# A change to a kernel

A Trainium2 kernel in raw Bass. Each change is traced through the code before it is run; then its result is given, and at the end why.

## The inputs

From the reference program:

~~~python
D_MODEL = 1024
BATCH = 1
SEQ = 512
DEPTH = 1
CHUNK = 64
Q_BLOCK = 128
ROPE_THETA = 500000.0
EPS = 1e-6
NEG = -1e30
MLA_HEADS = 8
MLA_Q_LORA = 384
MLA_KV_LORA = 256
MLA_NOPE = 64
MLA_ROPE = 32
MLA_V = 64
DSA_HEADS = 8
DSA_HEAD_DIM = 64
DSA_ROT = DSA_HEAD_DIM // 4
IDX_HEADS = 8
IDX_DIM = 64
IDX_ROT = IDX_DIM // 4
DSA_TOPK_MAX = 256
N_GROUPS = 8
EXPERTS_PER_GROUP = 4
N_EXPERTS = N_GROUPS * EXPERTS_PER_GROUP
EXPERT_FF = 256
TOPK_IN_GROUP = 2
IN_SIZES = (
    MLA_Q_LORA,
    MLA_KV_LORA,
    MLA_ROPE,
    DSA_HEADS * DSA_HEAD_DIM,
    DSA_HEADS * DSA_HEAD_DIM,
    DSA_HEADS * DSA_HEAD_DIM,
    IDX_HEADS * IDX_DIM,
    IDX_DIM,
    IDX_HEADS,
    D_MODEL,
    D_MODEL,
)
IN_WIDTH = sum(IN_SIZES)
N_META = 16
CONV_WIDTH = D_MODEL
CONV_KERNEL = 31
RWKV_HEAD = 64
RWKV_HEADS = D_MODEL // RWKV_HEAD
RWKV_WIDTH = RWKV_HEADS * RWKV_HEAD
DECAY_LORA = 64
ICLR_LORA = 64
GATE_LORA = 160
D_FF = 2816
FFN_KERNEL = 3
ALPHA = (2.0 * DEPTH) ** 0.25
def setup_inputs(seed=0):
    out = dict(first_inputs(seed))
    for name, value in second_inputs(seed + 1).items():
        if name != "x":
            out[name + "_2"] = value
    return out
def setup_inputs(seed=0):
    import zlib
    import numpy as np
    out = dict(_drawn_inputs(seed))
    spreads = {}
    factors = {'mla_q_norm_g': 2.944, 'b_router_group': 2.857, 'b_router_expert': 3.609}
    for name, (base, spread) in spreads.items():
        noise = np.random.default_rng([zlib.crc32(name.encode()), seed]).standard_normal(out[name].shape)
        drawn = base * np.exp(spread * noise) if base else spread * noise
        out[name] = __import__('jax').numpy.asarray(drawn.astype(out[name].dtype))
    for name, factor in factors.items():
        out[name] = (out[name] * factor).astype(out[name].dtype)
    return out
~~~

## The kernel

This version passes the check below. Parts that the changes do not touch are left out, as marked.

~~~python
import itertools
from contextlib import ExitStack
import numpy as np
import concourse.bass as bass
from concourse import mybir
F32 = mybir.dt.float32
F32R = mybir.dt.float32r
ALU = mybir.AluOpType
ACT = mybir.ActivationFunctionType
AX = mybir.AxisListType.X
P = 128
D = 1024
KD = D // P
T1 = 512
META = 16
# ... lines 16 to 23 left out
HEADS = 8
NOPE, ROPE_D = 64, 32
HD = 64
# ... lines 27 to 59 left out
PCOL, _n = {}, 0
for _name, _c in PARAM_COLS:
    PCOL[_name] = _n
    _n += _c
N_PARAMS = _n
# ... lines 65 to 76 left out
C1, N1 = offsets(CONST1)
C2, N2 = offsets(CONST2)
EPS_RMS, EPS_LN, EPS_GN = 0, 1, 2
# ... lines 80 to 117 left out
    c2 = np.zeros((P, N2), f)
# ... lines 119 to 196 left out
    c0, c1, c2 = shape_constants()
# ... lines 198 to 208 left out
def program(nc, x_t, slabs, moe_slabs, params_d, router_bias, const0, const1, const2, meta_rows, final_row, out):
    top = ExitStack()
    with top:
        count = [0]
        first_sems = []
        def sem(name, first=None):
            count[0] += 1
            if first is None:
                return top.enter_context(nc.semaphore(name))
            first_sems.append(nc.alloc_semaphore(name=name))
            return first_sems[-1]
        def sbt(ctx, name, shape, dt=F32):
            return ctx.enter_context(nc.sbuf_tensor(name, shape, dt))
# ... lines 222 to 228 left out
        acc = [top.enter_context(nc.psum_tensor(f"acc{j}", [P, 2, 512], F32)) for j in range(4)]
        ring = [sbt(top, f"ring{j}", [P, 1024]) for j in range(RING)]
        par = sbt(top, "par", [P, N_PARAMS])
# ... lines 232 to 235 left out
        def link(e, eng, ins):
            c = chains[e]
            c[1] += 1
            ins.then_inc(c[0], 1)
            eng.wait_ge(c[0], c[1])
        def k0(name, n=P, at=0):
            return c0[:, C0[name] + at:C0[name] + at + n]
        def pcol(name, k, rows=P):
            return par[0:rows, PCOL[name] + k:PCOL[name] + k + 1]
        def A(j, t, rows=P, r0=0):
# ... lines 246 to 253 left out
        def load_slabs(sp, name=None):
# ... lines 255 to 280 left out
        class Weights:
# ... lines 282 to 302 left out
            def pool(self, pool, n):
# ... lines 304 to 307 left out
                at = split_rank[n] % self.depth
# ... lines 309 to 329 left out
        class Operand:
# ... lines 331 to 340 left out
            def act(self, act, first=0, end=None):
                for k in range(first, end or self.kt):
# ... lines 343 to 345 left out
                    scaling, func, gain, bias = self.finish
# ... lines 347 to 394 left out
        def pe_tiles(pe, w, name, kt, nt, x, t, ready, freed, rows=P, first=0, slots=4, then=None, ahead=None, mid=None, prior=None, lead=0):
# ... lines 396 to 409 left out
            for i in range(lead, nt):
# ... lines 411 to 420 left out
                for k in range(kt):
# ... lines 422 to 424 left out
                    n, at = SLAB0[name] + b // 8, b % 8 * P
# ... lines 426 to 451 left out
        def normalize(tag, src, dst, kt, t, mean, gain, bias=None, eps=EPS_RMS, func=None, sent=None, left=None, enter=None, split=None):
            centre = bias is not None
            summed, centred, squared, sq_used, rooted, scaled = norm_sems
# ... lines 455 to 458 left out
            with ExitStack() as ctx:
                sq = [sbt(ctx, f"{tag}_sq{i}", [P, t]) for i in range(4)]
                std = sbt(ctx, tag + "_std", [P, t])
                rstd = left or sbt(ctx, tag + "_rstd", [P, t])
                with block() as b:
# ... lines 464 to 489 left out
                    def _(act):
# ... lines 491 to 505 left out
                        nc.scalar.activation(fold(std[:, :], t), A(1, t), ACT.Sqrt,
                                             bias=k0("eps", 1, eps)).then_inc(rooted, 1)
                        if split and enter:
                            split[0].act(act, split[0].ahead(split[1])[1])
                        if centre and not left:
                            for k in range(kt):
                                wait(act, scaled, k + 1)
                                ins = nc.scalar.activation(dst(k), dst(k), func or ACT.Identity, scale=gain(k),
                                                           bias=bias(k))
# ... lines 515 to 548 left out
        class RunningNorm:
# ... lines 550 to 569 left out
                    mm = nc.tensor.matmul(acc[3][:, s, 0:hi - lo], k0("mean1024"), self.S[:, lo:hi], start=True, stop=True)
# ... lines 571 to 573 left out
                    mm = nc.tensor.matmul(acc[0][0:self.W, bank, c:c + 1], left[:, self.chunk(c)], k0("mean1024", 1),
                                          start=first and c == 0, stop=not first and c == self.n - 1)
                return mm
            def pe_spread(self, j, diag):
                for c in range(self.n):
                    s, at = self.off(c)
                    mm = nc.tensor.matmul(acc[j][:, s, at:at + self.W], k0("mean1024")[0:self.W, :],
                                          diag[0:self.W, self.chunk(c)], start=True, stop=True)
                return mm
            def pe_end(self, pe):
# ... lines 584 to 589 left out
                self.wait(pe, "squared", 8)
                self.pe_total(1, self.sq[3], False).then_inc(running["totalled"], 1)
# ... lines 592 to 595 left out
            def dve_tile(self, dve, i, evicted):
                tt, stt = nc.vector.tensor_tensor, nc.vector.scalar_tensor_tensor
                x, t, S, Q, sq = self.x, self.t, self.S, self.Q, self.sq
                def centre(k):
                    stt(out=fold(x(k), t), in0=A(3, t), scalar=-4.0, in1=fold(x(k), t), op0=ALU.mult,
                        op1=ALU.add).then_inc(running["centred"], 1)
                def add(k):
                    self.wait(dve, "centred", k + 1)
# ... lines 604 to 619 left out
                if i == 4:
                    add(4)
                    self.wait(dve, "squared", 2)
                    tt(Q, sq[0], sq[1], ALU.add).then_inc(running["q_used"], 2)
                for k in {4: (2, 3), 5: (4,), 6: (5, 6)}.get(i, ()):
                    if k == 4:
                        add(5)
                    if k == 5:
                        self.wait(dve, "centred", 7)
                        tt(S, S, x(6), ALU.add).then_inc(running["s_done"], 1)
                    self.wait(dve, "squared", k + 1)
                    self.wait(dve, "q_used", k)
                    tt(Q, Q, sq[k % 4], ALU.add).then_inc(running["q_used"], 1)
            def dve_end(self, dve):
                tt, ts, W, n = nc.vector.tensor_tensor, nc.vector.tensor_scalar, self.W, self.n
                mean, mm, var, std, rstd = (x[0:W, 0:n] for x in self.small[0:5])
                def diagonal(to, col):
                    for c in range(n):
                        ins = ts(to[0:W, self.chunk(c)], k0("ident")[0:W, 0:W], col[:, c:c + 1], float(D), ALU.mult, ALU.mult)
# ... lines 639 to 642 left out
                link("dve", dve, tt(mm, mean, mean, ALU.mult))
# ... lines 644 to 646 left out
                self.wait(dve, "rooted", 1)
                link("dve", dve, nc.vector.reciprocal(rstd, std))
# ... lines 649 to 659 left out
            def act_table(self, act):
                nc.scalar.activation(self.small[5][:, 0:1], k0("eps", 1, self.eps), ACT.Sqrt)
            def act_tile(self, act, i):
                for k in range(4) if i == 3 else range(i, i + 1) if i > 3 else ():
                    self.wait(act, "centred", k + 1)
                    if k >= 4:
                        self.wait(act, "q_used", k - 3)
                    nc.scalar.activation(self.sq[k % 4], self.x(k), ACT.Square).then_inc(running["squared"], 1)
            def act_end(self, act):
                W, n = self.W, self.n
                self.wait(act, "var_made", 1)
# ... lines 671 to 679 stand in the diff
                def k1(name, n=P, at=0):
                    return c1[:, C1[name] + at:C1[name] + at + n]
                h = sbt(c1x, "h", [P, KD, T1])
                c0_here = sem("c0_here", True)
                x_here = [sem(f"x_here{k}", True) for k in range(KD)]
                def load(sp):
                    sp.dma_start(c0[:, :], const0).then_inc(c0_here, 16)
                    for k in range(KD):
                        sp.dma_start(xt[:, k, :], x_t[:, k, :]).then_inc(x_here[k], 16)
                    sp.dma_start(par[:, :], params_d).then_inc(loaded, 16)
                    load_slabs(sp)
                    sp.dma_start(c1[:, :], const1).then_inc(c1_here, 16)
                    sp.wait_ge(loaded, 16)
                def arrived(eng, k):
                    if k == 0:
                        eng.wait_ge(c0_here, 16)
                    eng.wait_ge(x_here[k], 16)
                c1_here = sem("c1_here", True)
                with ExitStack() as mix:
                    mix_rstd = sbt(mix, "mix_rstd", [P, T1])
                    in_ctx = ExitStack()
                    in_w = Weights(in_ctx, "in", side="right")
# ... lines 702 to 732 stand in the diff
                def _(sp):
                    for t in range(4):
                        sp.dma_start(x[t][:, :], moe_d[t * P:(t + 1) * P, :]).then_inc(came[t], 16)
                    sp.dma_start(c2[:, :], const2).then_inc(const2_in, 16)
                    for t in range(4):
                        sp.wait_ge(came[t], 16)
                    sp.wait_ge(const2_in, 16)
                @b.gpsimd
                def _(pool):
                    nc.clear_and_free_semaphores(first_sems)
                    for n in first_slabs:
# ... lines 744 to 776 stand in the diff
                        nc.scalar.activation(one(root, t), one(var, t), ACT.Sqrt, scale=1.0 / D, bias=one(ease, t)).then_inc(rooted, 1)
                    for t in range(4):
                        act.wait_ge(added, t + 1)
                        if t:
                            act.wait_ge(squared, t)
                        nc.scalar.activation(spare[0][:, :], x[t][:, :], ACT.Square, accum_out=one(sq, t)).then_inc(squared, 1)
# ... lines 783 to 785 left out
                        nc.scalar.activation(spare[1][:, :], y[t][:, :], ACT.Square, bias=one(minus, t), accum_out=one(var, t)).then_inc(centred, 1)
                    rooted_variance(3)
                @b.vector
# ... lines 789 to 801 stand in the diff
                        v.tensor_tensor(x[t][:, :], x[t][:, :], x1[:, t, :], ALU.add).then_inc(added, 1)
                        dve.wait_ge(added, t + 1)
                        L(v.tensor_tensor_reduce(y[t][:, :], x[t][:, :], gain, 1.0, 0.0, ALU.mult, ALU.add, one(total, t)))
                        v.tensor_scalar(one(minus, t), one(total, t), -1.0 / D, None, ALU.mult).then_inc(gained, 1)
                    def easing(t):
                        dve.wait_ge(squared, t + 1)
                        v.tensor_scalar(one(ease, t), one(sq, t), EPS_OF_LN / D, EPS_OF_LN * EPS_OF_RMS, ALU.mult, ALU.add).then_inc(eased, 1)
                    def normal(t):
                        dve.wait_ge(rooted, t + 1)
                        L(v.reciprocal(one(root, t), one(root, t)))
                        dve.wait_ge(gained, t + 1)
                        v.tensor_scalar(y[t][:, :], y[t][:, :], one(minus, t), one(root, t), ALU.add, ALU.mult).then_inc(normed, 1)
                    for t in range(4):
                        scaled(t)
                        easing(t)
# ... lines 817 to 823 stand in the diff
            qi_at = here()
            qi, ki = sbt(att, "qi", [P, 4, T1]), sbt(att, "ki", [P, T1])
            vb = sbt(att, "vb", [P, 4, 512])
            wi = sbt(att, "wi", [P, 4, HEADS])
            gb = sbt(att, "gb", [P, KD, T1])
            cc_at = here()
            cc = sbt(att, "cc", [P, 5, T1])
            kr = sbt(att, "kr", [P, T1])
            sel = [None] + [sbt(att, f"sel{i}", [P, (i + 1) * P]) for i in range(1, 4)]
            ga = h
            def rotated(dve, swapped, sined, cosed, roped, i, x, kind, prod):
# ... lines 835 to 837 left out
                nc.vector.tensor_tensor(prod[i % 2][0:rows, :], prod[i % 2][0:rows, :],
                                        k1("sin96" if kind else "sin64", T1)[0:rows, :], ALU.mult).then_inc(sined, 1)
                nc.vector.tensor_tensor(x, x, k1("cos96" if kind else "cos64", T1)[0:rows, :], ALU.mult).then_inc(cosed, 1)
# ... lines 841 to 846 left out
            FIRST_ROPE, KR = 5, 10
            NT = len(dests)
            with ExitStack() as px:
                px.enter_context(in_ctx)
                hx = Operand(px, "in", KD, T1)
                hx.start(lambda k: h[:, k, :], (lambda k: nc.vector.scalar_tensor_tensor(
                    out=h[:, k, :], in0=xt[:, k, :], scalar=pcol("norm_mix_g", k), in1=mix_rstd[:, :], op0=ALU.mult,
# ... lines 854 to 859 left out
                with block() as b:
                    sq = lambda i: gb[:, i % 4, :]
# ... lines 862 to 864 left out
                    def _(pe):
                        def late(i):
                            if i == 0:
                                pe.wait_ge(c1_here, 16)
                            if i < FIRST_ROPE:
                                pe.wait_ge(c_sq, i + 1)
                                n, mat, k, kt = (2, "mean384", i, 3) if i < 3 else (3, "mean256", i - 3, 2)
                                nc.tensor.matmul(acc[n][:, 1, :], k1(mat), sq(i), start=(k == 0), stop=(k == kt - 1)).then_inc(c_summed, 1)
# ... lines 873 to 903 left out
                    def _(act):
# ... lines 905 to 908 left out
                        def take(i):
                            act.wait_ge(tile_ready, i + 1)
                            rows = 96 if i == KR else P
                            nc.scalar.activation(dests[i], acc[i % 4][0:rows, 0, :], ACT.Copy,
                                                 scale=-HD ** -0.5 if KR < i <= KR + 4 else 1.0).then_inc(tile_out, 1)
# ... lines 914 to 921 left out
                            if i == KR + 4:
                                act.wait_ge(wi_ready, 1)
                                nc.scalar.activation(wi[:, :, :], acc[0][:, 1, 0:32].rearrange("p (t n) -> p t n", t=4), ACT.Copy,
                                                     scale=HEADS ** -0.5)
# ... lines 926 to 931 left out
                    def _(dve):
                        hx.dve(dve)
                        dve.wait_ge(c1_here, 16)
                        for i in range(NT - FIRST_ROPE):
                            dve.wait_ge(tile_out, FIRST_ROPE + i + 1)
                            rotated(dve, swapped, sined, cosed, roped, i, dests[FIRST_ROPE + i], FIRST_ROPE + i == KR, prod)
                            if i == 5:
# ... lines 939 to 942 left out
                                for k in range(5):
                                    gain = pcol("mla_q_norm_g", k) if k < 3 else pcol("mla_kv_norm_g", k - 3)
# ... lines 945 to 956 left out
                with ExitStack() as ix, block() as b:
# ... lines 958 to 977 left out
                    def _(act):
                        def relus(which):
                            for u in which:
# ... lines 981 to 984 left out
                                nc.scalar.activation(rel[u % 8][:, 0:nk], acc[u % 4][:, 1, 0:nk], ACT.Relu,
                                                     scale=HD ** -0.5).then_inc(logit_out, 1)
# ... lines 987 to 997 left out
                    def _(dve):
                        for u, (qt, hd) in enumerate(units):
# ... lines 1000 to 1004 left out
                            else:
                                dve.wait_ge(rel_used, u)
                                ins = nc.vector.scalar_tensor_tensor(out=s[:, :], in0=rel[u % 8][:, 0:nk], scalar=wt,
# ... lines 1008 to 1029 left out
            with ExitStack() as ux, block() as b:
# ... lines 1031 to 1046 left out
                def _(act):
                    for i in range(16):
                        act.wait_ge(up_ready, i + 1)
                        d, rows, scale = (qa, 96, -(NOPE + ROPE_D) ** -0.5) if i < 8 else (ka, 64, 1.0)
                        nc.scalar.activation(d[0:rows, i % 8, :], acc[i % 4][0:rows, 0, :], ACT.Copy, scale=scale).then_inc(up_out, 1)
                    for tok in range(4):
                        act.wait_ge(va_ready, tok + 1)
                        nc.scalar.activation(va[:, tok, :], acc[tok][:, 0, :], ACT.Copy)
# ... lines 1055 to 1060 left out
                def _(pool):
                    for hd in range(HEADS):
                        link("pool", pool, nc.gpsimd.tensor_copy(ka[64:96, hd, :], kr[64:96, :]))
# ... lines 1064 to 1066 left out
            split_at = lambda n, hi_at, lo_at: Split(*(nc.alloc_sbuf_tensor_at(f"{n}_x{half}", [P, 4, T1], F32R, offset=at)
                                                       for half, at in (("hi", hi_at), ("lo", lo_at))))
            oa, ob = split_at("oa", cc_at, tables_at), split_at("ob", qi_at, va_at)
            causal = lambda qt: k1("causal", (qt + 1) * P, T1 - (qt + 1) * P)
            w = Weights(mix, "wo", 2, side="right")
# ... lines 1072 to 1076 left out
            late.close()
            oy_ready, oy_out, y_sum = sem("oy_ready", True), sem("oy_out", True), sem("y_sum", True)
            xo_ready, xo_out = sem("xo_ready", True), sem("xo_out", True)
            gained, squared, tallied = sem("xo_gained", True), sem("xo_squared", True), sem("xo_tallied", True)
# ... lines 1081 to 1086 stand in the diff
                    def tally(k):
                        o = PCOL["router"] + 40 * k
# ... lines 1089 to 1098 stand in the diff
                    pe_tiles(pe, w, "w_out", KD, KD, yx, T1, xo_ready, xo_out, then=behind, prior=(oy_out, 16))
                    tally(6)
                    tally(7)
                @b.scalar
                def _(act):
# ... lines 1104 to 1108 left out
                    for j, slab in enumerate(slab_range("w_o_b") + w.ahead("w_out")):
                        w.act(act, slab)
                        while n < min(2 * j - 3, KD):
                            summed(n)
# ... lines 1113 to 1118 stand in the diff
                        if i >= 4:
                            act.wait_ge(tallied, i - 3)
                        nc.scalar.activation(sq[i % 4][:, :], xt[:, i, :], ACT.Square).then_inc(squared, 1)
                    tile_loop(act, w, [("w_out", KD, 8)], take)
                @b.vector
                def _(dve):
# ... lines 1125 to 1130 stand in the diff
                        nc.vector.tensor_tensor(d[:, i % 8, :], acc[i % 4][:, 0, :], g[:, i % 8, :],
                                                ALU.mult).then_inc(oy_out, 1)
                        if i >= 9:
                            both(i - 9)
                        if i >= 12:
                            yx.low(dve, i - 12)
# ... lines 1137 to 1151 stand in the diff
            s_ready, s_out, probs, scaled, pt_ready, pt_out, o_ready, o_hi, o_lo = attend_sems
            pairs = [(kind, qt, i) for kind in kinds for qt in range(4) for i in range(HEADS // 2)]
            NP = len(pairs)
            two = range(2)
# ... lines 1156 to 1167 stand in the diff
                    def scores(p):
                        (q, key, v, bias, o), qt, i = pairs[p]
                        if p >= 2:
                            pe.wait_ge(s_out, 2 * p - 2)
                        for h_ in two:
                            nc.tensor.matmul(sbank(p, h_), q(2 * i + h_, qt * P, (qt + 1) * P), key(2 * i + h_, keys(p)),
                                             start=True, stop=True).then_inc(s_ready, 1)
                    def turn(p):
                        for h_ in two:
                            pe.wait_ge(scaled, 2 * p + h_ + 1)
                            if p >= 1:
                                pe.wait_ge(pt_out, 2 * p + h_ - 1)
                            for kt in range(pairs[p][1] + 1):
                                mm = nc.tensor.transpose(acc[2][:, h_, kt * P:(kt + 1) * P],
                                                         scr(p, h_)[:, kt * P:(kt + 1) * P], k0("ident"))
                            mm.then_inc(pt_ready, 1)
                    def values(p):
                        (q, key, v, bias, o), qt, i = pairs[p]
# ... lines 1186 to 1188 left out
                        for kt in range(qt + 1):
                            for h_ in two:
                                hd = 2 * i + h_
                                mm = nc.tensor.matmul(obank(p)[64 * h_:64 * h_ + 64, :], v[:, kt, hd * 64:hd * 64 + 64],
                                                      pt[h_][:, kt * P:(kt + 1) * P], start=(kt == 0), stop=(kt == qt))
# ... lines 1194 to 1196 left out
                    for p in range(NP + 1):
                        if p + 2 < NP:
# ... lines 1199 to 1201 left out
                        if p < NP:
                            turn(p)
                @b.vector
                def _(dve):
                    def add_bias(p):
                        bias = pairs[p][0][3]
                        for h_ in two:
                            dve.wait_ge(s_ready, 2 * p + h_ + 1)
                            if p >= 3:
                                dve.wait_ge(pt_ready, 2 * (p - 3) + h_ + 1)
                            nc.vector.tensor_tensor_reduce(scr(p, h_), sbank(p, h_), bias(pairs[p][1]), 1.0, 3e38,
                                                           ALU.add, ALU.min, one(mn, p, h_)).then_inc(s_out, 1)
                    def normal(p):
                        for h_ in two:
                            dve.wait_ge(probs, 2 * p + h_ + 1)
                            link("dve", dve, nc.vector.reciprocal(one(ri, p, h_), one(rs, p, h_)))
                            nc.vector.tensor_scalar(scr(p, h_), scr(p, h_), one(ri, p, h_), None, ALU.mult).then_inc(scaled, 1)
# ... lines 1219 to 1233 left out
                def _(act):
                    def exps(p):
                        for h_ in two:
                            act.wait_ge(s_out, 2 * p + h_ + 1)
                            nc.scalar.activation(scr(p, h_), scr(p, h_), ACT.Exp, bias=one(mn, p, h_),
                                                 scale=-1.0, accum_out=one(rs, p, h_)).then_inc(probs, 1)
                    def evacuate(p):
                        for h_ in two:
                            act.wait_ge(pt_ready, 2 * p + h_ + 1)
                            if p >= 1:
                                act.wait_ge(o_ready, p)
                            nc.scalar.activation(pt[h_][:, 0:keys(p)], acc[2][:, h_, 0:keys(p)], ACT.Copy).then_inc(pt_out, 1)
                    def high(p):
                        act.wait_ge(o_ready, p + 1)
                        nc.scalar.activation(to(p, pairs[p][0][4].hi), obank(p), ACT.Copy).then_inc(o_hi, 1)
# ... lines 1249 to 1263 left out
        def route(xt, x1, h, k1, h_tok, comb, rank, passes):
            biased, hot_made, ranked = sem("rt_biased", True), sem("rt_hot", True), sem("rt_ranked", True)
            shifted, exped, paired, exped2 = sem("rt_shifted", True), sem("rt_exped", True), sem("rt_paired", True), sem("rt_exped2", True)
            turned, parted, kept = sem("rt_turned", True), sem("rt_parted", True), sem("rt_rows_kept", True)
            x_turned, x_parted = sem("rt_x_turned", True), sem("rt_x_parted", True)
            with ExitStack() as rx, block() as b:
# ... lines 1270 to 1278 left out
                rstd, dummy = sbt(rx, "rt_rstd", [P, 4]), sbt(rx, "rt_dummy", [P, 2])
                cleared, lgt_made, lg_turned = sem("rt_cleared", True), sem("rt_lgt_made", True), sem("rt_lg_turned", True)
                rooted, inverted = sem("rt_rooted", True), sem("rt_inverted", True)
# ... lines 1282 to 1300 left out
                        mm = nc.tensor.transpose(by_token[:, tok, :], lgt[:, tok * P:(tok + 1) * P], k0("ident")[0:96, 0:96])
# ... lines 1302 to 1313 left out
                            nc.tensor.matmul(acc[3][:, 1, 8 * tok:8 * tok + 8], k1("before" if t == tok else "ones"),
                                             hot[:, t, :], start=(t == 0), stop=(t == tok))
# ... lines 1316 to 1329 left out
                def _(dve):
                    v = nc.vector
                    L = lambda ins: link("dve", dve, ins)
# ... lines 1333 to 1343 left out
                    def first_best(x, top, n, rev, tmp, best, signal=None):
# ... lines 1345 to 1348 left out
                        ins = v.tensor_tensor(best, tmp, bc(9, n), ALU.is_equal)
# ... lines 1350 to 1485 left out
                            mm = nc.tensor.transpose(bank(5 + k // 4)[:, k % 4 * P:k % 4 * P + P], rows[:, k * P:(k + 1) * P], k0("ident"))
# ... lines 1487 to 1508 left out
                                mm = nc.tensor.transpose(bank(4)[:, f * P:(f + 1) * P], hid[e % 2][:, f * P:(f + 1) * P], k0("ident"))
# ... lines 1510 to 1723 left out
        def convolution_and_keys(cx, w, cp, cv, cv_at, v_at, a_at, wa, xg, h, r, k, v, a, wc, k2, last_y):
# ... lines 1725 to 1737 left out
            meta_hi, full_made = sem("h_meta_hi"), [sem("h_full_even"), sem("h_full_odd")]
# ... lines 1739 to 1757 left out
            with ExitStack() as nx, block() as b:
# ... lines 1759 to 1931 left out
                def _(dve):
# ... lines 1933 to 1939 left out
                        nc.vector.tensor_scalar(h[:, q, META:], from_turned(q), pcol("ln_in_g", q), pcol("ln_in_b", q),
                                                ALU.mult, ALU.add).then_inc(full_made[0], 1)
                    def conv(n):
# ... lines 1943 to 1949 left out
                        else:
                            d = fold(cv[:, q, :], T2) if j == TAPS - 1 else csum(q)
                            ins = nc.vector.scalar_tensor_tensor(out=d, in0=x, scalar=tap(q, j), in1=csum(q),
# ... lines 1953 to 2058 left out
                def _(pool):
# ... lines 2060 to 2067 left out
                    nc.gpsimd.tensor_copy(own[:, :, :], k0("ident")[0:16, 0:16].unsqueeze(2).to_broadcast([16, 16, 64])).then_inc(owned, 1)
# ... lines 2069 to 2075 left out
                    for q in range(1, 8):
                        pool.wait_ge(squared, q + 1)
                        ins = nc.gpsimd.tensor_tensor(total_sq, sq(0) if q == 1 else total_sq, sq(q), ALU.add)
# ... lines 2079 to 2106 left out
        def recurrence(r, k, v, kk, a, o, wc, k2, kk_r, last_y):
# ... lines 2108 to 2211 left out
            with ExitStack() as nx, block() as b:
# ... lines 2213 to 2216 left out
                X = unit("X")
# ... lines 2218 to 2227 left out
                S = [sbt(nx, f"S{i}", [P, 8, 64]) for i in range(3)]
# ... lines 2229 to 2372 left out
                                mm = nc.tensor.transpose(rows, x, k0("ident"))
# ... lines 2374 to 2756 left out
        def group_norm_and_gate(xt, r, k, v, o, xg, k2, h, w):
            squared, varred, rooted = (sem("gn_" + n) for n in ("squared", "varred", "rooted"))
            inverted, spread, scaled, shifted = (sem("gn_" + n) for n in ("inverted", "spread", "scaled", "shifted"))
            prod_made, bonus, bonus_read = (sem("gn_" + n) for n in ("prod", "bonus", "bonus_read"))
            added, g_ready, gated, sig = (sem("gn_" + n) for n in ("added", "g_ready", "gated", "sig"))
            with ExitStack() as nx, block() as b:
                sq = [xt[:, 2 * i:2 * i + 2, :].rearrange("p a t -> p (a t)")[:, 0:T3] for i in range(4)]
# ... lines 2764 to 2812 left out
                def _(act):
# ... lines 2814 to 2819 left out
                    nc.scalar.activation(fold(root[:, :], T3), A(2, T3, 16), ACT.Sqrt,
                                         bias=k0("eps", 1, EPS_GN)[0:16, :]).then_inc(rooted, 1)
                    for n in w.ahead("gate_b"):
                        w.act(act, n)
                    for i in range(8):
                        act.wait_ge(scaled, i + 1)
                        nc.scalar.activation(o[:, i, O3:], o[:, i, O3:], ACT.Identity, scale=pcol("lnx_g", i),
                                             bias=pcol("lnx_b", i)).then_inc(shifted, 1)
# ... lines 2828 to 2854 left out
                    nc.gpsimd.tensor_copy(own[:, :, :], k0("ident")[0:16, 0:16].unsqueeze(2).to_broadcast([16, 16, 64])).then_inc(owned, 1)
# ... lines 2856 to 2868 left out
        def merge(h, y, gb, o, w, fw):
# ... lines 2870 to 2873 left out
            with ExitStack() as px, block() as b:
# ... lines 2875 to 2896 left out
                def _(act):
                    w.begin(act, ["gate_b"], hx)
                    def take(i):
                        if i < 8:
                            act.wait_ge(g_ready, i + 1)
                            nc.scalar.activation(fold(gb[:, i, O3:], T3), A(i % 4, T3), ACT.Sigmoid,
                                                 bias=pcol("b_gate", 8 + i)).then_inc(g_out, 1)
# ... lines 2904 to 2948 left out
        def ffn(h, free_at, spare_at, ln1, w, w_at):
            up_ready, up_read, tapped, silued, hid_made = (sem("ff_" + n) for n in ("up_ready", "up_read", "tapped", "silued", "hid"))
            dn_ready, dn_out, stored = sem("ff_dn_ready"), sem("ff_dn_out"), sem("out_stored")
            with ExitStack() as fx:
# ... lines 2953 to 2959 left out
                spare = [free_at + 2 * 4096 + 4 * T1 * i for i in range(4)] + spare_at + [
# ... lines 2961 to 2966 left out
                with ExitStack() as ux, block() as b:
# ... lines 2968 to 2992 left out
                    def _(act):
# ... lines 2994 to 3026 left out
                        nc.scalar.activation(mean2[:, :], acc[1][:, 0, :], ACT.Copy).then_inc(mean2_here, 1)
                        for k in range(8):
                            act.wait_ge(scaled2, k + 1)
                            nc.scalar.activation(on(k), on(k), ACT.Identity, scale=pcol("ln2_g", k),
                                                 bias=pcol("ln2_b", k)).then_inc(out_made, 1)
                    @b.vector
                    def _(dve):
# ... lines 3034 to 3056 left out
                        for i in range(8):
                            dve.wait_ge(dn_ready, i + 1)
                            nc.vector.scalar_tensor_tensor(out=h[:, i, META:], in0=h[:, i, META:], scalar=ALPHA,
# ... lines 3060 to 3089 left out
                    def _(sp):
                        load_slabs(sp, "ffn_down")
                        for k in range(8):
                            sp.wait_ge(out_made, k + 1)
                            sp.dma_start(out[:, k, :], on(k)).then_inc(stored, 16)
# ... lines 3095 to 3102 stand in the diff
                c2 = sbt(second, "c2", [P, N2])
                x2 = x2r[:, 0, :, :]
# ... lines 3105 to 3111 stand in the diff
    import numpy as _np
    import concourse.bacc as _bacc
    from concourse.bass_utils import run_bass_kernel_spmd as _run
    nc = _bacc.Bacc("TRN2", target_bir_lowering=False, num_devices=1)
# ... lines 3116 to 3122 left out
    return _np.ascontiguousarray(_np.asarray(got).transpose(2, 1, 0).reshape(1, T1, D))
~~~

## The check

Each version is built for the chip and then run in the instruction-level simulator with its race detector on. The run must end, and the outputs must be finite and agree with the reference within bounds. A version can fail by a data race, a semaphore race, a deadlock, NaN or inf, wrong values, a read of memory that it has not written, or a refusal by the build. The simulator fills memory that was never written with NaN and refuses most reads of bytes that still belong to an earlier tile.

## Change 1, to the kernel above

~~~diff
--- before.py
+++ after.py
@@ -671,9 +671,9 @@
                 nc.scalar.activation(self.small[3][0:W, 0:n], self.small[2][0:W, 0:n], ACT.Sqrt,
                                      bias=k0("eps", 1, self.eps)[0:W, :]).then_inc(running["rooted"], 1)
         loaded, h_turned = sem("inputs_loaded"), sem("h_turned")
-        gain_in, meta_in = sem("ent_gain_in"), sem("ent_meta_in")
+        gain_in = sem("ent_gain_in")
         v_back = [sem("v_back_first"), sem("v_back_rest")]
-        def first_block(first, xt):
+        def first_block(first, xt, meta_t):
             with ExitStack() as c1x:
                 c1_at = -(-nc.sbuf_base // 32) * 32
                 c1 = sbt(c1x, "c1", [P, N1])
@@ -702,31 +702,28 @@
                     normalize("mix", lambda k: xt[:, k, :], lambda k: h[:, k, :], KD, T1, k0("mean1024"),
                               None, left=mix_rstd, enter=(load, arrived), split=(in_w, "c_q"))
                     with ExitStack() as att:
-                        attention_part(att, mix, xt, h, k1, mix_rstd, c1_here, in_ctx, in_w, c1_at + 4 * C1["cos64"])
+                        attention_part(att, mix, xt, h, k1, mix_rstd, meta_t, c1_here, in_ctx, in_w, c1_at + 4 * C1["cos64"])
                 x1 = first.enter_context(nc.sbuf_tensor("x1_tok", [P, 4, D], F32, side="right"))
-                gain, xm = xt[:, 0:2, :].rearrange("p a t -> p (a t)"), xt[0:META, 2:4, :].rearrange("p a t -> p (a t)")
+                gain = xt[:, 0:2, :].rearrange("p a t -> p (a t)")
                 def for_seam(sp):
                     sp.dma_start(gain, final_row.to_broadcast([P, D])).then_inc(gain_in, 16)
-                    sp.dma_start(xm, meta_rows).then_inc(meta_in, 16)
                 with ExitStack() as mx:
                     experts(mx, xt, x1, h, k1, for_seam)
-            return x1, gain, xm
-        def enter_second(x1, gain, xm, h, c2, turned, w, at):
+            return x1, gain
+        def enter_second(x1, gain, meta_t, h, c2, turned, w, at):
             const2_in = sem("const2_in")
             first_slabs = w.ahead("conv_in")
             came = [sem(f"ent_rows_in{t}") for t in range(4)]
             added, gained, squared, centred, eased, rooted, normed = (sem("ent_" + n) for n in (
                 "added", "gained", "squared", "centred", "eased", "rooted", "normed"))
-            m_squared, m_centred, m_rooted, m_normed, m_turned, m_out = (sem("ent_meta_" + n) for n in (
-                "squared", "centred", "rooted", "normed", "turned", "out"))
             bank = lambda i: acc[i // 2][:, i % 2, :]
             with ExitStack() as ex, block() as b:
                 rows = lambda n: nc.alloc_sbuf_tensor_at(n, [P, D], F32, offset=at + 4 * D * next(place))
                 place = itertools.count()
                 x, y = [rows(f"ent_x{t}") for t in range(4)], [rows(f"ent_y{t}") for t in range(4)]
-                spare, spare_m = [rows(f"ent_spare{i}") for i in range(2)], rows("ent_spare_meta")[0:META, :]
+                spare = [rows(f"ent_spare{i}") for i in range(2)]
                 total, minus, sq, var, ease, root = (sbt(ex, "ent_" + n, [P, 4]) for n in ("total", "minus", "sq", "var", "ease", "root"))
-                of_meta, dummy = sbt(ex, "ent_of_meta", [META, 4]), sbt(ex, "ent_dummy", [P, 1])
+                dummy = sbt(ex, "ent_dummy", [P, 1])
                 EPS_OF_LN, EPS_OF_RMS = 1e-5, 1e-6
                 one = lambda y, t: y[:, t:t + 1]
                 @b.sync
@@ -744,33 +741,18 @@
                         w.pool(pool, n)
                 @b.tensor
                 def _(pe):
-                    pe.wait_ge(m_normed, 1)
-                    for k in range(KD):
-                        mm = nc.tensor.transpose(bank(7)[:, META * k:META * k + META], xm[:, k * P:(k + 1) * P],
-                                                 k0("ident")[0:META, 0:META])
-                    mm.then_inc(m_turned, 1)
                     for t in range(4):
                         pe.wait_ge(normed, t + 1)
                         for k in range(KD):
-                            if t == 0 and k == 7:
-                                pe.wait_ge(m_out, KD)
                             mm = nc.tensor.transpose(bank(k)[:, t * P:(t + 1) * P], y[t][:, k * P:(k + 1) * P], k0("ident"))
                             if t == 3:
                                 mm.then_inc(turned, 1)
                 @b.scalar
                 def _(act):
                     nc.scalar.activation(dummy[:, :], k0("eps", 1, EPS_RMS), ACT.Sqrt)
+                    nc.scalar.activation(h[:, :, 0:META], meta_t[:, :, :], ACT.Copy)
                     for n in first_slabs:
                         w.act(act, n)
-                    act.wait_ge(m_centred, 1)
-                    nc.scalar.activation(spare_m, xm, ACT.Square, bias=of_meta[:, 1:2], accum_out=of_meta[:, 2:3]).then_inc(m_squared, 1)
-                    act.wait_ge(m_squared, 1)
-                    nc.scalar.activation(of_meta[:, 3:4], of_meta[:, 2:3], ACT.Sqrt, scale=1.0 / D,
-                                         bias=k0("eps", 1, EPS_LN)[0:META, :]).then_inc(m_rooted, 1)
-                    act.wait_ge(m_turned, 1)
-                    for k in range(KD):
-                        nc.scalar.activation(h[:, k, 0:META], bank(7)[:, META * k:META * k + META], ACT.Identity,
-                                             scale=pcol("ln_in_g", k), bias=pcol("ln_in_b", k)).then_inc(m_out, 1)
                     def rooted_variance(t):
                         act.wait_ge(eased, t + 1)
                         act.wait_ge(centred, t + 1)
@@ -789,13 +771,6 @@
                 def _(dve):
                     v = nc.vector
                     L = lambda ins: link("dve", dve, ins)
-                    dve.wait_ge(meta_in, 16)
-                    L(v.tensor_reduce(of_meta[:, 0:1], xm, AX, ALU.add))
-                    v.tensor_scalar(of_meta[:, 1:2], of_meta[:, 0:1], -1.0 / D, None, ALU.mult).then_inc(m_centred, 1)
-                    dve.wait_ge(m_rooted, 1)
-                    L(v.reciprocal(of_meta[:, 3:4], of_meta[:, 3:4]))
-                    dve.wait_ge(m_centred, 1)
-                    v.tensor_scalar(xm, xm, of_meta[:, 1:2], of_meta[:, 3:4], ALU.add, ALU.mult).then_inc(m_normed, 1)
                     dve.wait_ge(gain_in, 16)
                     def scaled(t):
                         dve.wait_ge(came[t], 16)
@@ -817,7 +792,7 @@
                         if t:
                             normal(t - 1)
                     normal(3)
-        def attention_part(att, mix, xt, h, k1, mix_rstd, c1_here, in_ctx, w, tables_at):
+        def attention_part(att, mix, xt, h, k1, mix_rstd, meta_t, c1_here, in_ctx, w, tables_at):
             here = lambda: -(-nc.sbuf_base // 32) * 32
             qk_at = here()
             qb, kb = sbt(att, "qb", [P, 4, T1]), sbt(att, "kb", [P, 4, T1])
@@ -1081,6 +1056,9 @@
             with ExitStack() as px, block() as b:
                 yx = Operand(px, "yo", KD, T1, hi=nc.alloc_sbuf_tensor_at("yo_xhi", [P, KD, T1], F32R, offset=qk_at))
                 sq = [sbt(px, f"xo_sq{i}", [P, T1]) for i in range(4)]
+                mrow, mspare, mstat = (sbt(px, "xo_meta_" + n, [META, c]) for n, c in (("rows", D), ("squares", D), ("stats", 4)))
+                m_in, m_centred, m_squared, m_rooted, m_normed, m_turned, m_scaled = (sem("meta_" + n, True) for n in (
+                    "in", "centred", "squared", "rooted", "normed", "turned", "scaled"))
                 yx.start(lambda k: h[:, k, :])
                 @b.tensor
                 def _(pe):
@@ -1089,10 +1067,17 @@
                         pe.wait_ge(gained, k + 1)
                         nc.tensor.matmul(acc[0][0:40, 1, :], par[:, o:o + 40], h[:, k, :], start=(k == 0), stop=(k == KD - 1))
                         pe.wait_ge(squared, k + 1)
-                        nc.tensor.matmul(acc[1][64:96, 1, :], k0("mean1024", 32), sq[k % 4][:, :], start=(k == 0),
+                        nc.tensor.matmul(acc[1][64:128, 1, :], k0("mean1024", 64), sq[k % 4][:, :], start=(k == 0),
                                          stop=(k == KD - 1)).then_inc(tallied, 1)
                     def behind(i):
-                        if i >= 2:
+                        if i == 2:
+                            pe.wait_ge(m_normed, 1)
+                            for k in range(KD):
+                                mm = nc.tensor.transpose(acc[3][:, 1, META * k:META * k + META], mrow[:, k * P:(k + 1) * P],
+                                                         k0("ident")[0:META, 0:META])
+                            mm.then_inc(m_turned, 1)
+                        if i >= 3 and i % 2:
+                            tally(i - 3)
                             tally(i - 2)
                     pe_tiles(pe, w, "w_o_a", 4, KD, oa, T1, oy_ready, oy_out)
                     pe_tiles(pe, w, "w_o_b", 4, KD, ob, T1, oy_ready, oy_out, first=8)
@@ -1113,6 +1098,11 @@
                             n += 1
                     for k in range(n, KD):
                         summed(k)
+                    act.wait_ge(m_centred, 1)
+                    nc.scalar.activation(mspare[:, :], mrow[:, :], ACT.Square, bias=mstat[:, 1:2], accum_out=mstat[:, 2:3]).then_inc(m_squared, 1)
+                    act.wait_ge(m_squared, 1)
+                    nc.scalar.activation(mstat[:, 3:4], mstat[:, 2:3], ACT.Sqrt, scale=1.0 / D,
+                                         bias=k0("eps", 1, EPS_LN)[0:META, :]).then_inc(m_rooted, 1)
                     def take(i):
                         act.wait_ge(xo_out, i + 1)
                         nc.scalar.activation(h[:, i, :], xt[:, i, :], ACT.Copy, scale=pcol("norm_ffn_g", i)).then_inc(gained, 1)
@@ -1125,6 +1115,9 @@
                     def both(i):
                         dve.wait_ge(oy_out, 9 + i)
                         nc.vector.tensor_tensor(h[:, i, :], h[:, i, :], gb[:, i, :], ALU.add).then_inc(y_sum, 1)
+                    dve.wait_ge(m_in, 16)
+                    link("dve", dve, nc.vector.tensor_reduce(mstat[:, 0:1], mrow[:, :], AX, ALU.add))
+                    nc.vector.tensor_scalar(mstat[:, 1:2], mstat[:, 0:1], -1.0 / D, None, ALU.mult).then_inc(m_centred, 1)
                     for i in range(16):
                         dve.wait_ge(oy_ready, i + 1)
                         d, g = (h, ga) if i < 8 else (gb, gb)
@@ -1137,15 +1130,31 @@
                     both(7)
                     for k in range(4, KD):
                         yx.low(dve, k)
+                    def meta_rows_normal():
+                        dve.wait_ge(m_rooted, 1)
+                        link("dve", dve, nc.vector.reciprocal(mstat[:, 3:4], mstat[:, 3:4]))
+                        nc.vector.tensor_scalar(mrow[:, :], mrow[:, :], mstat[:, 1:2], mstat[:, 3:4], ALU.add, ALU.mult).then_inc(m_normed, 1)
+                    def meta_columns():
+                        dve.wait_ge(m_turned, 1)
+                        by_channel = lambda name: par[:, PCOL[name]:PCOL[name] + KD].unsqueeze(2).to_broadcast([P, KD, META])
+                        nc.vector.tensor_tensor(meta_t[:, :, :], acc[3][:, 1, 0:KD * META].rearrange("p (k t) -> p k t", k=KD),
+                                                by_channel("ln_in_g"), ALU.mult).then_inc(m_scaled, 1)
+                        dve.wait_ge(m_scaled, 1)
+                        nc.vector.tensor_tensor(meta_t[:, :, :], meta_t[:, :, :], by_channel("ln_in_b"), ALU.add)
                     for i in range(8):
                         dve.wait_ge(xo_ready, i + 1)
                         nc.vector.tensor_tensor(xt[:, i, :], xt[:, i, :], acc[i % 4][:, 0, :],
                                                 ALU.add).then_inc(xo_out, 1)
+                        if i == 0:
+                            meta_rows_normal()
+                        elif i == 3:
+                            meta_columns()
                 @b.gpsimd
                 def _(pool):
                     w.all_pool(pool, ["w_o_a", "w_o_b", "w_out"])
                 @b.sync
                 def _(sp):
+                    sp.dma_start(mrow[:, :], meta_rows).then_inc(m_in, 16)
                     load_slabs(sp, "w_out")
         attend_sems = [sem("att_" + n, True) for n in ("s_ready", "s_out", "probs", "scaled", "pt_ready", "pt_out", "o_ready", "o_hi", "o_lo")]
         def attend(kinds, w):
@@ -1156,12 +1165,12 @@
             with ExitStack() as ax, block() as b:
                 sc = [[sbt(ax, f"att_sc{i}{h_}", [P, T1]) for h_ in two] for i in range(3)]
                 pt = [sbt(ax, f"att_pt{h_}", [P, T1]) for h_ in two]
-                mn, rs, ri = (sbt(ax, "att_" + n, [P, 2 * NP]) for n in ("mn", "rs", "ri"))
+                mn, rs, ri = (sbt(ax, "att_" + n, [P, 2 * 8]) for n in ("mn", "rs", "ri"))
                 keys = lambda p: (pairs[p][1] + 1) * P
                 sbank = lambda p, h_: acc[p % 2][:, h_, 0:keys(p)]
                 scr = lambda p, h_: sc[p % 3][h_][:, 0:keys(p)]
                 obank = lambda p: acc[3][:, p % 2, 0:P]
-                one = lambda x, p, h_: x[:, 2 * p + h_:2 * p + h_ + 1]
+                one = lambda x, p, h_: x[:, 2 * (p % 8) + h_:2 * (p % 8) + h_ + 1]
                 to = lambda p, half: half[:, pairs[p][2], pairs[p][1] * P:(pairs[p][1] + 1) * P]
                 @b.tensor
                 def _(pe):
@@ -3095,8 +3104,9 @@
                         sp.wait_ge(stored, 16 * 8)
         with ExitStack() as second:
             with ExitStack() as first:
+                meta_t = first.enter_context(nc.sbuf_tensor("meta_t", [P, KD, META], F32, side="right"))
                 xt = first.enter_context(nc.sbuf_tensor("xt", [P, KD, T1], F32, side="right"))
-                x1, gain, xm = first_block(first, xt)
+                x1, gain = first_block(first, xt, meta_t)
                 x2r_at = -(-nc.sbuf_base // 32) * 32
                 x2r = sbt(second, "x2r", [P, 2, KD, T2])
                 spare_at = [-(-nc.sbuf_base // 32) * 32]
@@ -3105,7 +3115,7 @@
                 spare_at.append(-(-nc.sbuf_base // 32) * 32)
                 wa = sbt(second, "wa", [P, T2])
                 def enter(w, at):
-                    enter_second(x1, gain, xm, x2, c2, h_turned, w, at)
+                    enter_second(x1, gain, meta_t, x2, c2, h_turned, w, at)
                     first.close()
                 second_block(x2r, x2r_at + 4 * KD * T2, spare_at, x2, c2, wa, enter)
 def kernel(**inputs):
~~~

### Trace

1. The hunks in order.
 - `first_block` takes `meta_t`; `meta_in` is removed.
 - `for_seam` no longer loads `xm`, and `xm` leaves the returns.
 - `enter_second` loses six `m_*` semaphores, `spare_m`, `of_meta`, the bank 7 transposes and the ScalarE and VectorE work on the meta rows. It gains one ScalarE copy `meta_t` to `h[:, :, 0:META]`.
 - The `xo` block gains `mrow`, `mspare`, `mstat` and seven semaphores. The second tally matmul writes `acc[1][64:128, 1, :]`. `behind` changes, with transposes into `acc[3]` bank 1. ScalarE, VectorE and one DMA are added.
 - `attend`: `mn`, `rs`, `ri` have 16 columns, indexed by `p % 8`.
 - `meta_t`, [128, 8, 16] fp32, is allocated on the right, before `xt`.

2. Arrival and mean. `sp.dma_start(mrow[:, :], meta_rows).then_inc(m_in, 16)` fills [16, 1024] and VectorE waits `m_in` 16. The reduction writes `mstat` column 0 under `link`, which waits for completion; column 1 then gets -mean with `m_centred` 1. ScalarE waits `m_centred`, writes column 2 through `accum_out`, waits `m_squared` 1 on itself, then writes column 3 and increments `m_rooted`. The same-engine read of column 2 therefore has its wait.

3. `meta_rows_normal` no longer waits `m_centred` before reading column 1. Is that a stale pointer scalar? VectorE waits `m_rooted`, which ScalarE raises only after its own wait on `m_centred`, so the write is ordered transitively. `link` covers the reciprocal. Overwriting `mrow` comes after the Square's read, since `m_squared` precedes `m_rooted`. This closes.

4. Transposes. `behind(2)` waits `m_normed` 1. Input slices are [16, 128], the identity is [16, 16], and outputs are [128, 16] at columns 0, 16, up to 112: 128 fp32 in one bank. The increment is on the last transpose; the Trainium skill states that TensorE matmuls complete in program order, so it covers all eight. `pe_tiles` results are read at `acc[i % 4][:, 0, :]`, and the tallies use bank 1 of `acc[0]` and `acc[1]`. No open group is in `acc[3]` bank 1, so no bits of another group are cleared.

5. Can `behind(2)` deadlock? `m_normed` comes after VectorE's `i == 0`, needing `xo_ready` 1, from tile 0. It also needs `m_rooted`. ScalarE raises that before its `tile_loop`, after `summed(k)` for all k; the sums come from `both(0..7)`, which VectorE issues before the `xo` loop. `m_centred` comes before the 16-trip loop. Nothing in that chain waits for a later tile. At `i == 3` VectorE waits `m_turned` after `xo_ready` 4, and tile 3 follows or surrounds `behind(2)` whichever side of the tile the hook is called on. No cycle.

6. The tally schedule. Calls are: `behind(3)` gives 0, 1; `behind(5)` gives 2, 3; `behind(7)` gives 4, 5; then `tally(6)`, `tally(7)`. All eight run once, with `start` at 0 and `stop` at 7. At odd i the total equals that of the old schedule, so PE's demand on `gained` and `squared` there is not earlier than before; at i = 4 and 6 it is smaller.
 ScalarE's side: `take(4)` waits `tallied` 1, given by `behind(3)`. `take(6)` waits `tallied` 3, given by `behind(5)`. `take(6)` already needs `xo_out` 7, hence tile 6, issued after `behind(5)`. `take(7)` needs 4, also from `behind(5)`. `sq[i % 4]` stays protected by `tallied` i-3. Closed.

7. The wider matmul. `k0("mean1024", 64)` is [128, 64], the output 64 partitions from 64, [64, 512] fp32, one bank. The start partition 64 fits a column tile of 64. The stationary and output extents agree. `first_mm` at k = 0 clears quadrants 2 and 3 of bank 1 of `acc[1]`; no printed access in this block uses quadrant 3 there. Rows 64 to 95 hold the same value as before. The reader in `route` is left out, but its old rows are unchanged.

8. `meta_columns`. One PSUM input and one SBUF input, the latter `par[:, c:c+8]` broadcast with step 0 over 16. `pcol(name, k)` is column c + k, so channel k meets its own gain. The layout (k t) matches the transpose's `META * k`. The in-place add waits `m_scaled` 1. The last add has no increment; its reader is ScalarE in a much later block. VectorE's following `xt` adds increment `xo_out` and are awaited by `take`; the queue is strict FIFO, and later stages pass through several block ends. The DVE read of `acc[3]` bank 1 may overlap PE in `acc[3]` bank 0, another bank, hence no collision.

9. The removed waits in `enter_second`. `m_normed`, `m_turned`, `m_out` and their producers go together; `xm` has no remaining use. `gain` still has `gain_in`. PE no longer waits before `bank(7)`, which no longer holds meta columns. The new copy writes `h[:, :, 0:META]` from `meta_t`, both [128, 8, 16]. Does a reader in the following block race, now that `m_out` is gone? ScalarE's later `rooted` increments feed `normed` and then `turned`, and the copy is first in that FIFO. `rooted` 4 precedes the last transposes and all `turned` increments. Ordered, for a reader that waits for `turned`.
 `meta_t` is released only by `first.close()` after the block. The values equal the old ones: (x - mean)·rstd·gain + bias.

10. `attend` with period 8. `mn`: does `add_bias(p + 8)` overwrite a column that `exps(p)` still reads? It waits `pt_ready` for pair p + 5; PE gave that after `scaled` for p + 5, which VectorE gave after `probs` for p + 5, and ScalarE is FIFO, so `exps(p)` is finished. `rs`: `exps(p + 8)` waits `s_out` from that `add_bias`, which lies after the linked reciprocal of p. `ri`: its reader's `scaled` increment for p is below the count for p + 5. For p = 0, 8 and any later pair the distance stays 8 against a pipeline of 3. All three close.

11. Semaphores. Seven new ones are in `first_sems`; seven old ones are gone, so the number live when `enter_second` has allocated is the same. They are cleared after their block. Each has one producing engine and is not reused.

12. Space. `meta_t` adds 512 bytes on the right through the first block. `attend` gives back 3·4·(2·NP - 16) bytes: 576 if NP is 32, 192 if it is 16; `kinds` at the calls is not printed. The `xo` block grows by 8192 bytes plus `mstat`, after `late.close()`. The total cannot be formed. Could the growth reach `ob`'s low half at `va_at`, or the right side? The lines placing `va_at` and the contents of `late` are left out; this stays the open risk.

13. Weighing. Every printed ordering closes. The riskiest new access is the reuse of `mn` and `rs`, closed for `mn` by `dve.wait_ge(pt_ready, 2 * (p - 3) + h_ + 1)` and for `rs` by the `s_out` wait of `exps`. What remains is placement: an overlap of the `xo` buffers with fixed-address tensors, or lack of space, neither shown by a printed line. The forecast is that the version passes.

Verdict before the run: it passes the check (chance of passing: 80 in 100).

### Result

The version passed the check. It also gave the right result on a Trainium2 chip.

## Why change 1 passed

A near version failed with a data race:

~~~text
RaceCondition: Single-core race (core 0)
READ(x2r) without proper synchronization with prior op WRITE(x2r) which is Pool instruction #95, but this READ is only synchronized with Pool instructions through #94.
Prior Instruction I-6218 :  PL TensorCopy out=[dt.float32@x2r_set:[[8448, 128], [528, 8], [1, 16]]] in=[dt.float32@meta_t_set:[[128, 128], [1, 128]]] 
Current Instruction I-9509 : ACT Activation out=[dt.float32r@h_xhi_set:[[4224, 128], [528, 8], [1, 16]]] in=[dt.float32@x2r_set:[[8448, 128], [528, 8], [1, 16]], 0, 1, 0] func=ActivationFunctionType.Copy  update:S[h_meta_hi]++1
~~~

From that version to this one:

~~~diff
--- before.py
+++ after.py
@@ -738,5 +738,4 @@
                 def _(pool):
                     nc.clear_and_free_semaphores(first_sems)
-                    nc.gpsimd.tensor_copy(h[:, :, 0:META], meta_t[:, :, :])
                     for n in first_slabs:
                         w.pool(pool, n)
@@ -752,4 +751,5 @@
                 def _(act):
                     nc.scalar.activation(dummy[:, :], k0("eps", 1, EPS_RMS), ACT.Sqrt)
+                    nc.scalar.activation(h[:, :, 0:META], meta_t[:, :, :], ACT.Copy)
                     for n in first_slabs:
                         w.act(act, n)
~~~

The easiest place to break is the hand-over of the meta columns to the second block. The old code ended it with `m_out`; the new copy, `nc.scalar.activation(h[:, :, 0:META], meta_t[:, :, :], ACT.Copy)`, carries no increment at all. It holds because it sits on ScalarE's queue ahead of the Square and Sqrt work. The Sqrt's `.then_inc(rooted, 1)` feeds `normal(t)`, then `normed`, then the last transposes that raise `turned`. The Trainium skill's PSUM page calls the ScalarE queue strict FIFO, so the fourth `rooted` increment also covers the copy.

The near version put the copy on Pool, before the `w.pool` calls, also with no increment. The message names that Pool TensorCopy (#95) writing the x2r columns, and a ScalarE Activation, the one that updates `h_meta_hi`, reading the same columns. That reader was synchronised with Pool only through #94. The printed chain to `turned` runs through ScalarE, VectorE and TensorE and never through a Pool instruction after the copy. On ScalarE, writer and reader share a queue, and ScalarE's own waits on `squared` and `centred`, raised by its later Squares, lie between them. The deciding rule, that a cross-engine read needs a wait covering the write, comes from the message; the chain comes from the code. The reader's own waits are left out.

The trace in hindsight. The forecast was right. Step 9 asked about a following reader once `m_out` was gone and closed it through `rooted`, `normed` and `turned`, for a reader that waits for `turned`. One detail there is false: "the copy is first in that FIFO"; it is second, after the `dummy` Sqrt. Step 8 leans partly on "several block ends", a guess, since `block` is left out, and the near run shows the one after the Pool copy did not order that copy for ScalarE. Its other reason holds: `xo_out` 5 follows the last `meta_columns` add and `take(4)` waits for it. Step 13 ranked the `mn` and `rs` reuse as riskiest, not this copy. Step 12 rested on left-out lines; the pass settles that space and placement hold.

To carry over. When a change removes the semaphore on a hand-over between blocks and moves the write to another engine, find a later increment, on a compute instruction or a drain of the writer's own queue, that the reader's waits reach; a block end alone did not order the Pool copy before the ScalarE read here.
